# Adaptive-norm hybrid transformer layer: stick-breaking and forget-gate attention, gated output projection

A Trainium2 kernel in Tile, and a series of changes to it. Each change is traced through the code, then its result is given.

The kernel normalizes and modulates `x`, projects it to queries, keys, values and gates for eight head pairs, runs stick-breaking attention on pairs 0 to 3 and forget-gate softmax attention on pairs 4 to 7, and ends with a gated output projection, a residual and a layer norm. Each fp32 operand of the projections is split into a rounded part and a remainder (`u_hi`/`u_lo`, `whi`/`wlo`), and three matmuls per block accumulate the product in PSUM. The start phase transposes blocks of `xt` into PSUM, lets ScalarE form `u_hi` and the full value, and forms `u_lo` by subtraction while the first five projections accumulate in `acc0`. Slots come from the tagged pools `cp`, `sb` and `ps`, and waits between engines follow from the tile accesses. `manual_schedule` keeps PE (and SP during the start) in code order, and `after(...)` adds ordering edges on one engine.

## The inputs

The reference program's inputs, by name, type and shape:

~~~text
x: float32 [1, 1024, 1024]
c: float32 [1, 1024]
w_ada: float32 [1, 1024, 3072]
b_ada: float32 [1, 3072]
w_in: float32 [1, 1024, 4104]
b_f: float32 [1, 8]
w_out: float32 [1, 1024, 1024]
ln_g: float32 [1, 1024]
ln_b: float32 [1, 1024]
~~~

## The kernel

This version passes the check below.

~~~python
from contextlib import ExitStack
import concourse.bass as bass
import concourse.tile as tile
from concourse import mybir
from concourse.masks import make_identity
from concourse._compat import with_exitstack
F32 = mybir.dt.float32
F32R = mybir.dt.float32r
AF = mybir.ActivationFunctionType
ALU = mybir.AluOpType
P = 128
SEQ = 1024
D = 1024
NB = 8
NPAIR = 8
HD = 64
EPS = 1e-5
ALPHA = 2.0 ** 0.25
SCALE = HD ** -0.5
MASKED = -1.0e30
BIG = 3.0e38
@with_exitstack
def tile_hybrid_layer(
    ctx: ExitStack,
    tc: tile.TileContext,
    x: bass.AP,
    c_t: bass.AP,
    b_ss: bass.AP,
    b_gate: bass.AP,
    w_ss: bass.AP,
    w_gate: bass.AP,
    w_qkg: bass.AP,
    w_vf: bass.AP,
    w_v: bass.AP,
    b_f: bass.AP,
    w_out: bass.AP,
    ln_g: bass.AP,
    ln_b: bass.AP,
    out: bass.AP,
):
    nc = tc.nc
    cp = ctx.enter_context(tc.tile_pool(name="const", bufs=1))
    sb = ctx.enter_context(tc.tile_pool(name="sb", bufs=1))
    ps = ctx.enter_context(tc.tile_pool(name="ps", bufs=1, space=bass.MemoryType.PSUM))
    dr = ctx.enter_context(tc.tile_pool(name="dr", bufs=1, space=bass.MemoryType.DRAM))
    def big(tag, bufs, name, dt=F32, shape=None):
        return sb.tile(shape or [P, 1024], dt, tag=tag, bufs=bufs, name=name)
    def att_tile(name, dt=F32):
        return big("att", 6, name, dt)
    def pt_tile(which, name, dt=F32R, shape=None):
        return big("pth" if which == 0 else "ptl", 3, name, dt, shape)
    def acc_tile(name):
        return ps.tile([P, 512], F32, tag="acc", bufs=2, name=name)
    def pv_tile(name, other=False):
        return ps.tile([P, 512], F32, tag="fl" if other else "pv", bufs=1, name=name)
    def t_tile(name):
        return ps.tile([P, 512], F32, tag="T", bufs=2, name=name)
    def s_tile(name):
        return ps.tile([P, 2, 512], F32, tag="S", bufs=1, name=name)
    RING = 5
    WARM = (1, 0, 0, 0, 0)
    NORM_ON = {6: nc.vector, 7: nc.vector}
    FROW = 12
    SPACE = 5
    GATE = 3
    CASTS_FIRST = (2, 7)
    def after(*instructions):
        stack = ExitStack()
        for i in instructions:
            stack.enter_context(tc.issue_after(i.ins))
        return stack
    ident = cp.tile([P, P], F32, tag="ident", name="ident")
    make_identity(nc, ident)
    causal = cp.tile([P, P], F32, tag="causal", name="causal")
    nc.gpsimd.memset(causal, 0.0)
    nc.gpsimd.affine_select(out=causal, in_=causal, pattern=[[-1, P]], base=0,
                            channel_multiplier=1, compare_op=ALU.is_ge, fill=MASKED)
    ones = cp.tile([P, 1], F32, tag="ones", name="ones")
    nc.gpsimd.memset(ones, 1.0)
    half = cp.tile([P, 1], F32R, tag="half", name="half")
    nc.gpsimd.memset(half.bitcast(F32), 0.5)
    qz = [[cp.tile([P, P], F32R, tag=f"qz{h}{b}", name=f"qz{h}{b}") for b in range(2)] for h in range(2)]
    for h in range(2):
        for t in qz[h]:
            nc.gpsimd.memset(t.bitcast(F32), 0.0)
    gate = cp.tile([P, D], F32, tag="gate", name="gate")
    mhalf = cp.tile([P, 1], F32, tag="mhalf", name="mhalf")
    nc.gpsimd.memset(mhalf, -0.5)
    y_dr = dr.tile([NPAIR, P, SEQ], F32, tag="y_dr", name="y_dr")
    wo_dr = dr.tile([2, NPAIR, P, D], F32, tag="wo_dr", name="wo_dr")
    f_dr = dr.tile([8, SEQ], F32, tag="f_dr", name="f_dr")
    def raw_tile(name):
        return sb.tile([P, 528], F32, tag="wraw", bufs=2, name=name)
    def ring_w(key):
        return [sb.tile([P, 528], F32R, tag=tag, bufs=RING, name=f"{tag}_{key}") for tag in ("whi", "wlo")]
    def fetch_w(key, src, n, scale=None, home=None):
        raw = raw_tile(f"raw_{key}")[:, :n]
        nc.sync.dma_start(raw, src)
        if scale is not None:
            nc.gpsimd.tensor_tensor(raw, raw, scale, op=ALU.mult)
        hi, lo = home or ring_w(key)
        nc.gpsimd.tensor_scalar(hi[:, :n], raw, 1.0, 1.0, op0=ALU.mult, op1=ALU.mult)
        nc.gpsimd.tensor_tensor(lo[:, :n], raw, hi.bitcast(F32)[:, :n], op=ALU.subtract)
        return hi, lo
    def fetch_half(p, m, h):
        return fetch_w(f"{p}_{m}_{h}", w_qkg[p, m, h], 512)
    def fetch_m(p, m):
        return [fetch_half(p, m, h) for h in range(2)]
    E = mybir.EngineType
    start_order = tc.manual_schedule(engines={E.PE, E.SP})
    start_order.__enter__()
    c_sb = cp.tile([P, NB], F32, tag="c_sb", name="c_sb")
    nc.scalar.dma_start(c_sb, c_t)
    xt, wss_sb = [], []
    def load_x(t):
        xi = att_tile(f"x_{t}") if t < 6 else pt_tile(0, f"x_{t}", F32)
        nc.sync.dma_start(xi, x[t * P:(t + 1) * P, :])
        xt.append(xi)
    def load_ss(kb):
        t = sb.tile([P, 2, D], F32, tag="v", bufs=3, name=f"wss_{kb}")
        for a in ((0, 1), (1, 2)):
            nc.sync.dma_start(t[:, a[0]:a[1], :], w_ss[kb, :, a[0]:a[1], :])
        wss_sb.append(t)
    bss_sb = cp.tile([P, NB, 2], F32, tag="bss", name="bss_sb")
    cm = cp.tile([P, NB], F32, tag="cm", name="cm")
    sc = cp.tile([P, NB], F32, tag="sc", name="sc")
    nc.scalar.activation(cm, c_sb, AF.Sigmoid)
    nc.gpsimd.tensor_tensor(sc, cm, c_sb, op=ALU.mult)
    sc_all = s_tile("sc_all")
    for kt in range(NB):
        nc.tensor.matmul(sc_all[:, kt // 4, kt % 4 * P:][:, :P], sc[:, kt:kt + 1].to_broadcast([P, P]), ident,
                         start=True, stop=True)
    powed, joined = [None], {}
    def ln_finish(st, name, with_eps=False):
        mv = sb.tile([P, 2], F32, tag="mv", bufs=3, name=f"mv_{name}")
        joined["last"] = nc.vector.bn_aggr(mv, st)
        rs = sb.tile([P, 2], F32, tag="rs", bufs=3, name=f"rs_{name}")
        var = mv[:, 1:2]
        if not with_eps:
            var = rs[:, 0:1]
            nc.gpsimd.tensor_scalar_add(var, mv[:, 1:2], EPS)
        powed[0] = nc.gpsimd.tensor_tensor(rs[:, 0:1], var, mhalf, op=ALU.pow)
        return mv, rs
    def ln_stats(src, name):
        st = sb.tile([P, 3, 6], F32, tag="st", bufs=3, name=f"st_{name}")[:, :2, :]
        nc.vector.bn_stats(st[:, 0, :], src[:, 0:512])
        nc.vector.bn_stats(st[:, 1, :], src[:, 512:1024])
        return ln_finish(st, name)
    u_hi = [big(f"u{kb}", 1, f"uh_{kb}", F32R) for kb in range(NB)]
    u_lo = [big(f"v{kb}", 1, f"ul_{kb}", F32R) for kb in range(NB)]
    modc = cp.tile([P, NB, 2], F32, tag="modc", name="modc")
    norm = {}
    def norm_stats(t):
        mv, rs = norm[t] = ln_stats(xt[t], f"a{t}")
        joined[t] = joined.pop("last")
        if t not in NORM_ON:
            nc.gpsimd.tensor_scalar(rs[:, 1:2], mv[:, 0:1], rs[:, 0:1], -1.0, op0=ALU.mult, op1=ALU.mult)
    def norm_x(t, a=0, b=D):
        mv, rs = norm[t]
        xs = xt[t][:, a:b]
        if t in NORM_ON:
            return NORM_ON[t].tensor_scalar(xs, xs, mv[:, 0:1], rs[:, 0:1], op0=ALU.subtract, op1=ALU.mult)
        return nc.scalar.activation(xs, xs, AF.Identity, scale=rs[:, 0:1], bias=rs[:, 1:2])
    def mod_term(kb, i):
        w = wss_sb[kb][:, i, :].rearrange("p (a b) -> p a b", a=2)
        return nc.vector.tensor_tensor_reduce(out=w, in0=sc_all, in1=w, op0=ALU.mult, op1=ALU.add, scale=1.0,
                                              scalar=bss_sb[:, kb, i:i + 1], accum_out=modc[:, kb, i:i + 1])
    xT = {}
    def u_turn(kb, a=0, b=512, tp=None, tiles=None):
        tp = xT[kb, a] = tp or t_tile(f"xT_{kb}_{a}")
        for t in tiles or range(a // P, b // P):
            nc.tensor.transpose(tp[:, t * P - a:t * P - a + P], xt[t][:, kb * P:(kb + 1) * P], ident)
    def u_high(kb, a=0, b=512):
        return nc.scalar.activation(u_hi[kb][:, a:b], xT[kb, a][:, :b - a], AF.Identity,
                                    scale=modc[:, kb, 0:1], bias=modc[:, kb, 1:2])
    def u_full(kb, a=0, b=512):
        full = xT[kb, a][:, :b - a]
        return nc.scalar.activation(full, full, AF.Identity, scale=modc[:, kb, 0:1], bias=modc[:, kb, 1:2])
    def u_round(kb, a=0, b=512):
        u_high(kb, a, b)
        return u_full(kb, a, b)
    def u_rest(kb, a=0, b=512):
        return nc.vector.tensor_tensor(u_lo[kb][:, a:b], xT.pop((kb, a))[:, :b - a],
                                       u_hi[kb].bitcast(F32)[:, a:b], op=ALU.subtract)
    def evac_q(p, ch, acc, qst, heads):
        s = slice(ch * 512, ch * 512 + 512)
        for h in heads:
            r = slice(h * HD, h * HD + HD)
            o = slice((1 - h) * HD, (1 - h) * HD + HD)
            nc.scalar.activation(qst[h][r, s], acc[r, :], AF.Copy, scale=SCALE)
            nc.vector.scalar_tensor_tensor(qst[h][o, s], acc[r, :], SCALE, qst[h].bitcast(F32)[r, s],
                                           op0=ALU.mult, op1=ALU.subtract)
    def evac_k(p, ch, acc, kst, klo, heads):
        s = slice(ch * 512, ch * 512 + 512)
        for h in heads:
            r = slice(h * HD, h * HD + HD)
            o = slice((1 - h) * HD, (1 - h) * HD + HD)
            first = nc.scalar.copy(kst[h][r, s], acc[r, :])
            kf = kst[h].bitcast(F32)
            nc.sync.dma_start(kf[o, s], kf[r, s])
            if p not in CASTS_FIRST:
                last = nc.vector.tensor_tensor(klo[r, s], acc[r, :], kf[r, s], op=ALU.subtract)
        if p in CASTS_FIRST:
            for h in heads:
                r = slice(h * HD, h * HD + HD)
                last = nc.vector.tensor_tensor(klo[r, s], acc[r, :], kst[h].bitcast(F32)[r, s], op=ALU.subtract)
        return first, last
    def evac_g(p, ch, acc, sg):
        s = slice(ch * 512, ch * 512 + 512)
        nc.scalar.activation(sg[:, s], acc, AF.Tanh, scale=0.5)
        nc.vector.scalar_tensor_tensor(sg[:, s], sg[:, s], 1.0, acc, op0=ALU.add, op1=ALU.mult)
    def m_step(acc, tiles, kt, ch):
        hi, lo = tiles[kt // 4]
        c = slice((kt % 4) * P, (kt % 4) * P + P)
        s = slice(ch * 512, ch * 512 + 512)
        nc.tensor.matmul(acc, hi[:, c], u_hi[kt][:, s], start=(kt == 0), stop=False)
        nc.tensor.matmul(acc, hi[:, c], u_lo[kt][:, s], start=False, stop=False)
        nc.tensor.matmul(acc, lo[:, c], u_hi[kt][:, s], start=False, stop=(kt == NB - 1))
    qst, kst, klo, sgt, vt = {}, {}, {}, {}, {}
    def make_q(p):
        qst[p] = [big("q", 4, f"q_{p}_{h}", F32R) for h in range(2)]
    def make_k(p):
        kst[p] = [big("k", 4, f"k_{p}_{h}", F32R) for h in range(2)]
        klo[p] = big("kl", 2, f"kl_{p}", F32R)
    def make_g(p):
        sgt[p] = big("sg", 2, f"sg_{p}")
    def evac_m(p, m, ch, acc, heads=(0, 1)):
        if m == 0:
            evac_q(p, ch, acc, qst[p], heads)
        elif m == 1:
            return evac_k(p, ch, acc, kst[p], klo[p], heads)
        else:
            evac_g(p, ch, acc, sgt[p])
    def gen_m(p, m):
        tiles = fetch_m(p, m)
        yield
        (make_q, make_k, make_g)[m](p)
        for ch in ((1, 0) if m == 2 and p >= 4 else (0, 1)):
            acc = acc_tile(f"m_{p}_{m}_{ch}")
            for kt in range(NB):
                m_step(acc, tiles, kt, ch)
                if kt == NB - 1:
                    evac_m(p, m, ch, acc)
                if kt % 2 == 1:
                    yield
    fsb = cp.tile([P, 8, NB], F32, tag="fsb", name="fsb")
    flf = cp.tile([P, 1 + 8 * NB], F32, tag="flf", name="flf")
    nc.gpsimd.memset(flf[:, 0:1], 0.0)
    later = cp.tile([P, 8, NB], F32, tag="later", name="later")
    nc.gpsimd.memset(later, 1.0)
    nc.gpsimd.memset(later[:, :, 0:1], 0.0)
    def make_v(g):
        for p in (2 * g, 2 * g + 1):
            vt[p] = sb.tile([P, NB, 256], F32R, tag="v", bufs=3, name=f"v_{p}")
    v_last = []
    def v_tile(g, t, acc, quarters):
        n = 264 if g == 1 else 256
        ts_ = slice(t * P, (t + 1) * P)
        for kt in range(NB):
            hi, lo = quarters[kt // 2]
            s = slice((kt % 2) * n, (kt % 2) * n + n)
            nc.tensor.matmul(acc[:, :n], u_hi[kt][:, ts_], hi[:, s], start=(kt == 0), stop=False)
            nc.tensor.matmul(acc[:, :n], u_lo[kt][:, ts_], hi[:, s], start=False, stop=False)
            nc.tensor.matmul(acc[:, :n], u_hi[kt][:, ts_], lo[:, s], start=False, stop=(kt == NB - 1))
            if kt == 3:
                yield
        for i in range(2):
            v4 = vt[2 * g + i].rearrange("p t (x c) -> p t x c", c=HD)
            a4 = acc[:, i * P:(i + 1) * P].rearrange("p (x c) -> p x c", c=HD)
            v_last[:] = [nc.scalar.copy(v4[:, t, 0::2, :], a4),
                         nc.vector.tensor_tensor(v4[:, t, 1::2, :], a4, v4.bitcast(F32)[:, t, 0::2, :],
                                                 op=ALU.subtract)]
        if g == 1:
            nc.vector.tensor_tensor(fsb[:, :, t], acc[:, 256:264], bf_sb, op=ALU.add)
        yield
    def gen_v(g, quarters=None, tiles=range(NB)):
        n = 264 if g == 1 else 256
        if quarters is None:
            quarters = []
            for h in range(4):
                src = w_vf[h] if g == 1 else w_v[g - (g > 1), h]
                quarters.append(fetch_w(f"v{g}_{h}", src, 2 * n))
        yield
        if g:
            make_v(g)
        for t in tiles:
            yield from v_tile(g, t, acc_tile(f"v_{g}_{t}"), quarters)
    def forget_logs():
        ff = fsb.rearrange("p h t -> p (h t)")
        ab = cp.tile([P, 64], F32, tag="fab", name="fab")
        lf = flf[:, 1:]
        nc.scalar.activation(ab, ff, AF.Abs)
        nc.scalar.activation(ab, ab, AF.Sigmoid)
        nc.scalar.activation(ab, ab, AF.Ln)
        nc.gpsimd.tensor_scalar(ff, ff, 0.0, 1.0, op0=ALU.min, op1=ALU.mult)
        nc.gpsimd.tensor_tensor(lf, ff, ab, op=ALU.add)
        return lf
    def forget_rows(lf):
        scratch = att_tile("fscratch")
        tri, fr = scratch[:, :P], scratch[:64, P:2 * P]
        nc.gpsimd.memset(tri, 1.0)
        nc.gpsimd.affine_select(out=tri, in_=tri, pattern=[[1, P]], base=0,
                                channel_multiplier=-1, compare_op=ALU.is_ge, fill=0.0)
        fp = t_tile("fcum")
        nc.tensor.matmul(fp[:, 64:129], ones.to_broadcast([P, P]), flf, start=True, stop=True)
        nc.tensor.matmul(fp[:, :64], tri, lf, start=True, stop=True)
        pre = fsb.rearrange("p h t -> p (h t)")
        nc.vector.tensor_tensor_scan(pre, fp[:, 64:128], later.rearrange("p h t -> p (h t)"), initial=0.0,
                                     op0=ALU.add, op1=ALU.mult)
        fc = cp.tile([P, 64], F32, tag="fab", name="fc")
        nc.vector.scalar_tensor_tensor(fc, fp[:, :64], -1.0, pre, op0=ALU.mult, op1=ALU.subtract)
        yield
        ft = t_tile("frow")[:64, :P]
        nc.tensor.transpose(ft, fc, ident)
        nc.scalar.copy(fr, ft)
        nc.sync.dma_start(f_dr.rearrange("h (t p) -> (h t) p", p=P), fr)
        yield
    fb = {}
    def load_fb(hh):
        fb[hh] = att_tile(f"fb_{hh}")
        nc.scalar.dma_start(fb[hh], f_dr[hh:hh + 1, :].to_broadcast([P, SEQ]))
    st_w, st_pt = {}, {}
    floor, ps_causal = [], []
    zq = {}
    turn = [0, 0]
    def att_query(u):
        p, h, i = u
        zq[u] = z = qz[h][turn[h] % 2]
        turn[h] += 1
        r = slice(h * HD, h * HD + HD)
        nc.scalar.copy(z[r, :], qst[p][h].bitcast(F32)[r, i * P:i * P + P])
    def att_causal(u):
        p, h, i = u
        if p >= 4:
            f = fb[2 * (p - 4) + h]
            dg = slice(i * P, i * P + P)
            nc.vector.tensor_tensor(f[:, dg], f[:, dg], ps_causal[0][:, :P] if ps_causal else causal, op=ALU.add)
    def att_scores(u, following):
        p, h, i = u
        z = zq.pop(u)
        ke = (i + 1) * P
        ns = 1 if ke <= 512 else 2
        w = ke // ns
        qs = slice(i * P, i * P + P)
        dg = slice(ke - P, ke)
        if p >= 4:
            f = fb[2 * (p - 4) + h]
        S = s_tile(f"S_{p}_{h}_{i}")
        for s in range(ns):
            ks = slice(s * w, s * w + w)
            nc.tensor.matmul(S[:, s, :w], qst[p][h][:, qs], kst[p][h][:, ks], start=True, stop=False)
            nc.tensor.matmul(S[:, s, :w], z, klo[p][:, ks], start=False, stop=True)
        v3 = lambda a: a[:, :ke].rearrange("p (a b) -> p a b", a=ns)
        if p >= 4:
            a = att_tile(f"a_{p}_{h}_{i}")
            nm = sb.tile([P, 1], F32, tag="nm", bufs=4, name=f"nm_{p}_{h}_{i}")
            l = sb.tile([P, 1], F32, tag="l", bufs=4, name=f"l_{p}_{h}_{i}")
            rows = nc.vector.tensor_tensor_reduce(out=v3(a), in0=S[:, :ns, :w], in1=v3(f),
                                           op0=ALU.add, op1=ALU.min, scale=-1.0, scalar=BIG,
                                           accum_out=nm)
            if following:
                with after(rows):
                    att_causal(following)
            nc.scalar.activation(a[:, :ke], a[:, :ke], AF.Exp, scale=-1.0, bias=nm, accum_out=l)
            nc.vector.reciprocal(l, l)
            nc.gpsimd.tensor_scalar(a[:, :ke], a[:, :ke], l, 1.0, op0=ALU.mult, op1=ALU.mult)
            st_w[u] = a
        else:
            kp = att_tile(f"kp_{p}_{h}_{i}")
            be = att_tile(f"be_{p}_{h}_{i}")
            nc.scalar.activation(v3(kp), S[:, :ns, :w], AF.Sigmoid, scale=-1.0)
            nc.scalar.activation(v3(be), S[:, :ns, :w], AF.Sigmoid)
            n = min(ke, 512)
            rv = kp[:, ke - n:ke][:, ::-1]
            scan = nc.vector.tensor_tensor_scan(rv, rv, floor[0][:, 512 - n:][:, ::-1], initial=0.0,
                                                op0=ALU.mult, op1=ALU.max)
            if ke > n:
                rv = kp[:, :ke - n][:, ::-1]
                scan = nc.vector.tensor_tensor_scan(rv, rv, floor[0][:, 0:1].to_broadcast([P, ke - n]),
                                                    initial=kp[:, ke - n:ke - n + 1], op0=ALU.mult, op1=ALU.max)
            with after(scan):
                att_causal(following)
            nc.gpsimd.tensor_tensor(be[:, :ke - 1], be[:, :ke - 1], kp[:, 1:ke], op=ALU.mult)
            nc.gpsimd.memset(be[:, ke - 1:ke], 0.0)
            st_w[u] = be
    def att_transpose(u):
        p, h, i = u
        a = st_w.pop(u)
        j, qo = i // 2, (i % 2) * P
        for g in range((i // 4) + 1):
            n = min(4, i + 1 - 4 * g)
            if (p, h, j, g) not in st_pt:
                st_pt[p, h, j, g] = [pt_tile(x, f"pt{x}_{p}_{h}_{j}_{g}", F32R, [P, 4, 256])
                                     for x in range(2)]
            hi, lo = st_pt[p, h, j, g]
            tp = t_tile(f"T_{p}_{h}_{i}_{g}")
            for b in range(n):
                kb = 4 * g + b
                nc.tensor.transpose(tp[:, b * P:(b + 1) * P], a[:, kb * P:(kb + 1) * P], ident)
            t3 = tp[:, :n * P].rearrange("p (a b) -> p a b", a=n)
            nc.scalar.copy(hi[:, :n, qo:qo + P], t3)
            nc.vector.tensor_tensor(lo[:, :n, qo:qo + P], t3, hi.bitcast(F32)[:, :n, qo:qo + P],
                                    op=ALU.subtract)
    y_last = []
    def att_pv(p, h, j):
        acc = pv_tile(f"pv_{p}_{h}_{j}")
        last = 2 * j + 1
        def product(part, kb, m=P, start=False, stop=False):
            pt = st_pt[p, h, j, kb // 4][part]
            q0 = P if kb == last else 0
            nc.tensor.matmul(acc[:m, q0:256], vt[p][:, kb, h * P:h * P + m], pt[:, kb % 4, q0:],
                             start=start, stop=stop)
        for kb in range(max(1, last - 1)):
            product(0, kb, start=kb == 0)
        product(0, last)
        for kb in range(last - 1):
            product(1, kb, HD)
        product(1, last, HD)
        if j:
            product(1, last - 1, HD)
        product(0 if j else 1, last - 1, stop=True)
        r = slice(h * HD, h * HD + HD)
        o = slice((1 - h) * HD, (1 - h) * HD + HD)
        qs = slice(j * 256, j * 256 + 256)
        ty = sb.tile([P, 512], F32, tag="ty", bufs=2, name=f"ty_{p}_{h}_{j}")
        tm, yt = ty[:, :256], ty[:, 256:]
        nc.scalar.copy(tm[r, :], acc[o, :256])
        nc.vector.tensor_tensor(yt[r, :], acc[r, :256], tm[r, :], op=ALU.add)
        nc.gpsimd.tensor_tensor(yt[r, :], yt[r, :], sgt[p][r, qs], op=ALU.mult)
        if p == NPAIR - 1:
            if not y_last:
                y_last.extend([big("sg", 2, "y7h", F32R), big("kl", 2, "y7l", F32R)])
            yh, yl = y_last
            nc.scalar.copy(yh[r, qs], yt[r, :])
            nc.gpsimd.tensor_tensor(yl[r, qs], yt[r, :], yh.bitcast(F32)[r, qs], op=ALU.subtract)
        else:
            nc.sync.dma_start(y_dr[p, r, qs], yt[r, :])
    def chain(gens):
        for g in gens:
            yield from g
    def beside(main, side):
        for x_ in main:
            next(side, None)
            yield
        for _ in side:
            pass
    START = ((0, 0), (0, 1), (0, 2), (1, 0), (1, 1))
    NW = 4
    xt_early = t_tile("xT_early")
    acc0 = [t_tile("st_q0"), acc_tile("st_k0"), acc_tile("st_g0"), pv_tile("st_q1"), pv_tile("st_k1", True)]
    raw_w, split, split_at, used = {}, {}, {}, [0]
    raws = []
    def start_raw(n):
        if used[0] % 2 == 0:
            raws.append(big("qk"[len(raws) // 4], 4, f"raws_{len(raws)}"))
        a = used[0] % 2 * 512
        used[0] += n
        return raws[-1][:, a:a + n * 512]
    def load_w4(kb, n=1):
        raw = start_raw(n).rearrange("p (m c) -> p m c", m=NW)
        src = w_qkg.rearrange("p m h k c -> (p m) h k c")[0:NW, kb // 4, :, kb % 4 * P:(kb % 4 + n) * P]
        nc.sync.dma_start(raw, src.rearrange("m k c -> k m c"))
        for d in range(n):
            raw_w["k", kb + d] = raw[:, :, d * P:(d + 1) * P]
    def load_w1(h):
        raw = w1_raw.pop(h)
        nc.sync.dma_start(raw, w_qkg[START[NW][0], START[NW][1], h])
        raw_w["h", h] = raw.rearrange("p (m c) -> p m c", m=4)
    def start_split(key):
        n = len(split)
        if n < RING:
            hi, lo = ring_w(f"st{n}")
        else:
            home = (pt_tile(1, f"hw_{n}") if n < RING + 3 else pt_tile(0, f"hw_{n}") if n == RING + 3
                    else big("sg", 2, f"hw_{n}", F32R))
            hi, lo = home[:, :512], home[:, 512:]
        split[key] = hi, lo
        h3, l3 = (t[:, :512].rearrange("p (m c) -> p m c", m=4) for t in (hi, lo))
        first = nc.gpsimd.tensor_scalar(h3, raw_w[key], 1.0, 1.0, op0=ALU.mult, op1=ALU.mult) if key == ("k", 0) \
            else nc.scalar.copy(h3, raw_w[key])
        split_at[key] = (first,
                         nc.gpsimd.tensor_tensor(l3, raw_w[key], h3.bitcast(F32), op=ALU.subtract))
    def start_steps(ns, accs, kb, a=0, b=512, parts=(0, 1)):
        s = slice(a, b)
        w = {}
        for n in ns:
            hi, lo = split[("k", kb) if n < NW else ("h", kb // 4)]
            at = n if n < NW else kb % 4
            w[n] = hi[:, at * P:at * P + P], lo[:, at * P:at * P + P]
        if 0 in parts:
            turns = [(n, x) for n in ns for x in range(2)] if kb > 2 else [(n, x) for x in range(2) for n in ns]
            for n, x in turns:
                nc.tensor.matmul(accs[n], w[n][x], u_hi[kb][:, s], start=(kb == 0 and x == 0), stop=False)
        if 1 in parts:
            for n in ns:
                nc.tensor.matmul(accs[n], w[n][0], u_lo[kb][:, s], start=False, stop=(kb == NB - 1))
    def busy(n):
        for _ in range(n):
            nc.tensor.matmul(acc0[NW].rearrange("p (a b) -> p a b", a=4), ident,
                             ident.rearrange("p (a b) -> p a b", a=1).to_broadcast([P, 4, P]),
                             start=True, stop=True)
    nc.scalar.dma_start(bss_sb, b_ss)
    for t in range(4):
        load_x(t)
    load_ss(0)
    load_w4(0)
    load_ss(1)
    load_w4(1)
    w1_raw = {h: start_raw(1) for h in range(2)}
    load_w1(0)
    load_ss(2)
    load_w4(2, 2)
    load_w1(1)
    busy(WARM[0])
    for t in range(4):
        norm_stats(t)
        if t:
            norm_x(t - 1)
        if t == 1:
            nc.gpsimd.tensor_scalar_add(bss_sb[:, :, 0], bss_sb[:, :, 0], 1.0)
    FIRST = 256
    norm_x(3, 0, FIRST)
    for i in range(2):
        mod_term(0, i)
    load_ss(3)
    for t in range(4):
        u_turn(0, tp=xt_early, tiles=(t,))
        u_turn(1, tp=acc0[NW], tiles=(t,))
        busy(WARM[1 + t])
    start_split(("k", 0))
    u_high(0)
    lo0 = sb.tile([P, 512], F32, tag="ty", bufs=2, name="u_first")
    rounded = nc.scalar.activation(lo0, xT.pop((0, 0))[:, :512], AF.Identity, scale=modc[:, 0, 0:1], bias=modc[:, 0, 1:2])
    nc.gpsimd.tensor_tensor(u_lo[0][:, :512], lo0, u_hi[0].bitcast(F32)[:, :512], op=ALU.subtract)
    mod_term(1, 0)
    mod_term(1, 1)
    with after(rounded):
        norm_x(3, FIRST, D)
    start_split(("k", 1))
    load_ss(4)
    load_w4(4, 2)
    for p in range(2):
        make_q(p)
        make_k(p)
    ALL = range(NW + 1)
    v0_w, v0_raw = {}, {}
    spare = big("sg", 2, "v0_w2", F32R)
    v0_home = {2: (spare[:, :512], spare[:, 512:]),
               3: [sb.tile([P, 512], F32R, tag="ty", bufs=2, name=f"v0_w3_{x}") for x in range(2)]}
    def v0_load(n):
        if n == 0:
            home = sb.tile([P, 4, 512], F32R, tag="v", bufs=3, name="v0_home")
            v0_home.update({m: (home[:, 2 * m], home[:, 2 * m + 1]) for m in range(2)})
        v0_raw[n] = start_raw(1)
        nc.sync.dma_start(v0_raw[n], w_v[0, n])
    def v0_split(n):
        hi, lo = v0_w[n] = v0_home[n]
        nc.scalar.copy(hi, v0_raw[n])
        nc.gpsimd.tensor_tensor(lo, v0_raw[n], hi.bitcast(F32), op=ALU.subtract)
    for kb in range(NB):
        last = kb == NB - 1
        if last:
            start_steps(ALL[:2], acc0, kb)
            for n in range(2):
                evac_m(*START[n], 0, acc0[n])
            start_steps(ALL[2:], acc0, kb)
            break
        start_steps(ALL[:4], acc0, kb, parts=(0,))
        if kb:
            u_turn(kb + 1, tp=xt_early)
        with after(split_at["k", kb + 1][0]):
            high = u_high(kb + 1)
        if kb == 0:
            with after(high):
                start_split(("h", 0))
            high = split_at["h", 0][0]
        with after(high):
            full = u_full(kb + 1)
        sums = [mod_term(kb + 2, 0)] if kb + 2 < NB else [joined[4]]
        with after(*sums):
            rest = u_rest(kb + 1)
        if kb + 2 < NB:
            with after(rest):
                mod_term(kb + 2, 1)
        if kb == 0:
            start_steps(ALL[:4], acc0, kb, parts=(1,))
        else:
            if kb == 1:
                start_steps(ALL[4:], acc0, 0)
            start_steps(ALL[4:], acc0, kb, parts=(0,))
            start_steps(ALL, acc0, kb, parts=(1,))
        if kb + 2 < NB:
            with after(*([full] if kb == 1 else [])):
                start_split(("k", kb + 2))
        if kb == 2:
            start_split(("h", 1))
        if kb + 5 < NB:
            load_ss(kb + 5)
            if kb == 0:
                load_w4(6, 2)
        if kb == 2:
            for n in range(2):
                v0_load(n)
            load_x(4)
            for n in range(2, 4):
                v0_load(n)
            for t in range(5, NB):
                load_x(t)
        if kb == 5:
            with after(*split_at["k", NB - 1]):
                for n in range(4):
                    v0_split(n)
            norm_stats(4)
            norm_stats(5)
            norm_x(4)
        if kb == 6:
            with after(rest):
                for t in (6, 7):
                    norm_stats(t)
            make_v(0)
    wg = {}
    def load_gate(kt):
        wg[kt] = att_tile(f"wg_{kt}")
        nc.sync.dma_start(wg[kt], w_gate[kt])
    def gate_term(kt, h):
        s = slice(h * 512, h * 512 + 512)
        if kt == 0:
            nc.gpsimd.tensor_scalar(gate[:, s], wg[kt][:, s], sc[:, 0:1], 1.0, op0=ALU.mult, op1=ALU.mult)
        else:
            nc.gpsimd.tensor_scalar(wg[kt][:, s], wg[kt][:, s], sc[:, kt:kt + 1], 1.0, op0=ALU.mult, op1=ALU.mult)
            nc.gpsimd.tensor_tensor(gate[:, s], gate[:, s], wg[kt][:, s], op=ALU.add)
    def gen_gate():
        parts = [pt_tile(0, f"gate_{x}") for x in range(2)]
        nc.scalar.copy(parts[0], gate)
        nc.gpsimd.tensor_tensor(parts[1], gate, parts[0].bitcast(F32), op=ALU.subtract)
        for _ in range(GATE):
            yield
        for h in range(2):
            s = slice(h * 512, h * 512 + 512)
            gp = t_tile(f"gate_{h}")
            for part in range(2):
                nc.tensor.matmul(gp, half.to_broadcast([P, P]), parts[part][:, s], start=(part == 0), stop=(part == 1))
            nc.vector.scalar_tensor_tensor(gate[:, s], bg[:, s], 0.5, gp, op0=ALU.mult, op1=ALU.add)
            yield
    def late_round(kb):
        u_turn(kb, 512, 1024)
        return u_round(kb, 512, 1024), u_rest(kb, 512, 1024)
    make_g(0)
    late_acc = s_tile("st_late")
    def v_first(t, acc):
        for _ in v_tile(0, t, acc, v0_w):
            pass
    v_first(0, late_acc[:, 0, :])
    with after(*v_last):
        for t in (5, 6, 7):
            norm_x(t)
    v_first(1, t_tile("v_0_1"))
    v_first(2, late_acc[:, 1, :])
    late_round(0)
    rounded = late_round(1)
    v_first(3, acc_tile("v_0_3"))
    acc1 = [late_acc[:, 0, :], late_acc[:, 1, :]]
    evacs = [(2, 0), (3, 0), (3, 1), (4, 0), (4, 1)]
    for kb in range(NB):
        if kb + 2 < NB:
            rounded = late_round(kb + 2)
        start_steps(range(2), acc1, kb, 512, 1024)
        if kb < 4:
            load_gate(kb)
            gate_term(kb, 0)
            gate_term(kb, 1)
        if kb == 3:
            v0_w.update((n, fetch_w(f"v0_{n}b", w_v[0, n], 512)) for n in (2, 3))
            for kt in range(4, NB):
                load_gate(kt)
                gate_term(kt, 0)
                gate_term(kt, 1)
            bg = pt_tile(1, "bg", F32)
            nc.sync.dma_start(bg, b_gate.to_broadcast([P, D]))
        if kb < len(evacs):
            n, h = evacs[kb]
            with after(*rounded):
                evac_m(*START[n], 0, acc0[n], (h,))
    acc1 += [pv_tile("st_g0b", True), pv_tile("st_q1b"), acc_tile("st_k1b")]
    for n in range(5):
        if n >= 2:
            for kb in range(NB):
                start_steps((n,), acc1, kb, 512, 1024)
        last_evac = evac_m(*START[n], 1, acc1[n])
        if n == 2:
            floor.append(ps.tile([P, 512], F32, tag="fl", bufs=1, name="floor"))
            nc.vector.memset(floor[0][:, :512 - P], 0.0)
            nc.scalar.copy(floor[0][:, 512 - P:], ident)
    bf_sb = cp.tile([P, 8], F32, tag="bf", name="bf_sb")
    nc.sync.dma_start(bf_sb, b_f.to_broadcast([P, 8]))
    start_order.__exit__(None, None, None)
    pe_order = tc.manual_schedule(engines={E.PE})
    pe_order.__enter__()
    def gen_forget():
        logs = forget_logs()
        for _ in range(FROW):
            yield
        yield from forget_rows(logs)
    wo = {}
    def load_wo(pr):
        hi = big(f"u{pr}", 1, f"woh_{pr}", F32R)
        lo = big(f"v{pr}", 1, f"wol_{pr}", F32R)
        nc.sync.dma_start(hi.bitcast(F32), wo_dr[0, pr])
        nc.sync.dma_start(lo.bitcast(F32), wo_dr[1, pr])
        wo[pr] = (hi, lo)
    def gen_split_out():
        for pr in range(NPAIR):
            for h in range(2):
                s = slice(h * 512, h * 512 + 512)
                hi, lo = fetch_w(f"o{pr}_{h}", w_out[pr * P:(pr + 1) * P, s], 512, gate[:, s])
                nc.sync.dma_start(wo_dr[0, pr, :, s], hi.bitcast(F32)[:, :512])
                nc.sync.dma_start(wo_dr[1, pr, :, s], lo.bitcast(F32)[:, :512])
                for _ in range(SPACE):
                    yield
    lgb = {}
    def load_ln():
        lgb[0] = sb.tile([P, 2, D], F32, tag="v", bufs=3, name="lngb")
        nc.sync.dma_start(lgb[0][:, 0, :], ln_g.to_broadcast([P, D]))
        nc.sync.dma_start(lgb[0][:, 1, :], ln_b.to_broadcast([P, D]))
    ps_ln = []
    def ln_to_psum():
        both = s_tile("ps_gain")
        ps_ln.append([both[:, c, :] for c in range(2)])
        ps_ln.append([t_tile(f"ps_bias_{c}") for c in range(2)])
        for i in range(2):
            for c in range(2):
                nc.scalar.copy(ps_ln[i][c], lgb[0][:, i, c * 512:c * 512 + 512])
    y_t = {}
    def load_y(t):
        ts_ = slice(t * P, (t + 1) * P)
        for p0, n in ((0, 4), (4, 3)):
            raw = raw_tile(f"yr_{t}_{p0}")[:, :n * P]
            nc.sync.dma_start(raw.rearrange("p (a q) -> p a q", q=P),
                              y_dr[p0:p0 + n, :, ts_].rearrange("a p q -> p a q"))
            hi, lo = y_t[t, p0 // 4] = ring_w(f"y_{t}_{p0}")
            nc.gpsimd.tensor_scalar(hi[:, :n * P], raw, 1.0, 1.0, op0=ALU.mult, op1=ALU.mult)
            nc.gpsimd.tensor_tensor(lo[:, :n * P], raw, hi.bitcast(F32)[:, :n * P], op=ALU.subtract)
    o_acc = {}
    OUT_ORDER = (6, 7, 4, 5, 2, 3, 0, 1)
    def groups(t):
        return ((0, 512), (512, 768), (768, 1024)) if t == OUT_ORDER[-1] else ((0, 512), (512, 1024))
    def o_step(t, h, pr):
        if pr == 0:
            o_acc[t, h] = acc_tile(f"o_{t}_{h}")
        acc = o_acc[t, h]
        if pr == NPAIR - 1:
            yh, yl = (v[:, t * P:(t + 1) * P] for v in y_last)
        else:
            yh, yl = (v[:, pr % 4 * P:][:, :P] for v in y_t[t, pr // 4])
        hi, lo = wo[pr]
        s = slice(*groups(t)[h])
        acc = acc[:, :s.stop - s.start]
        nc.tensor.matmul(acc, yh, hi[:, s], start=(pr == 0), stop=False)
        nc.tensor.matmul(acc, yl, hi[:, s], start=False, stop=False)
        nc.tensor.matmul(acc, yh, lo[:, s], start=False, stop=(pr == NPAIR - 1))
    res = {}
    def o_half(t, h):
        ts_ = slice(t * P, (t + 1) * P)
        s = slice(*groups(t)[h])
        ng = len(groups(t))
        if h == 0:
            xr = big("k", 4, f"xr_{t}")
            nc.sync.dma_start(xr, x[ts_, :])
            res[t] = (att_tile(f"r_{t}"), xr, sb.tile([P, 3, 6], F32, tag="st", bufs=3, name=f"st_b{t}")[:, :ng, :])
        r, xr, st = res[t]
        nc.vector.scalar_tensor_tensor(r[:, s], xr[:, s], ALPHA, o_acc[t, h][:, :s.stop - s.start],
                                       op0=ALU.mult, op1=ALU.add)
        nc.vector.bn_stats(st[:, h, :], r[:, s])
        final = t == OUT_ORDER[-1]
        if final and h == 0:
            nc.gpsimd.tensor_scalar_add(st[:, 0, 2:3], st[:, 0, 2:3], EPS * D)
        if h == ng - 1:
            mv, rs = ln_finish(st, f"b{t}", with_eps=final)
            cuts = ((0, 512), (512, 832)) if t == OUT_ORDER[-1] else ((0, 512), (512, 1024))
            for a, b in cuts:
                gain, bias = ((ps_ln[i][a // 512][:, :b - a] for i in range(2)) if ps_ln else
                              (lgb[0][:, i, a:b] for i in range(2)))
                nc.vector.scalar_tensor_tensor(r[:, a:b], r[:, a:b], mv[:, 0:1], gain,
                                               op0=ALU.subtract, op1=ALU.mult)
                nc.vector.scalar_tensor_tensor(r[:, a:b], r[:, a:b], rs[:, 0:1], bias,
                                               op0=ALU.mult, op1=ALU.add)
                nc.sync.dma_start(out[ts_, a:b], r[:, a:b])
            if t == OUT_ORDER[-1]:
                e = slice(832, 1024)
                nc.gpsimd.tensor_scalar(rs[:, 1:2], mv[:, 0:1], rs[:, 0:1], -1.0, op0=ALU.mult, op1=ALU.mult)
                nc.scalar.activation(r[:, e], r[:, e], AF.Identity, scale=rs[:, 0:1], bias=rs[:, 1:2])
                nc.gpsimd.tensor_tensor(r[:, e], r[:, e], lgb[0][:, 0, e], op=ALU.mult)
                nc.vector.tensor_tensor(r[:, e], r[:, e], ps_ln[1][1][:, 832 - 512:], op=ALU.add)
                nc.sync.dma_start(out[ts_, e], r[:, e])
    def gen_out_first(t):
        for h in range(2):
            for pr in range(NPAIR - 1):
                o_step(t, h, pr)
                yield
    def gen_out_last(t):
        for h in range(2):
            o_step(t, h, NPAIR - 1)
            o_half(t, h)
            yield
    def gen_out(t):
        for h in range(len(groups(t))):
            for pr in range(NPAIR):
                o_step(t, h, pr)
                if pr == NPAIR - 1:
                    o_half(t, h)
                yield
    def gen_last_g(p):
        tiles = fetch_m(p, 2)
        yield
        make_g(p)
        accs = [acc_tile(f"m_{p}_2_{ch}") for ch in range(2)]
        for kt in range(NB):
            for ch in (1, 0):
                m_step(accs[ch], tiles, kt, ch)
            if kt == NB - 1:
                for ch in (1, 0):
                    evac_m(p, 2, ch, accs[ch])
            load_wo(kt)
            yield
    fillers = chain([
        beside(chain([gen_v(0, v0_w, range(4, NB)), gen_m(1, 2)]), gen_gate()),
        gen_m(2, 0), gen_m(2, 1), gen_v(1),
        beside(chain([gen_m(2, 2), gen_m(3, 0), gen_m(3, 1), gen_m(3, 2)]), gen_forget()),
        gen_m(4, 0), gen_m(4, 1), gen_v(2),
        beside(chain([gen_m(4, 2), gen_m(5, 0), gen_m(5, 1), gen_m(5, 2),
                      gen_m(6, 0), gen_m(6, 1), gen_v(3), gen_m(6, 2),
                      gen_m(7, 0), gen_m(7, 1)]), gen_split_out()),
        gen_last_g(7),
    ])
    FILL = (18, 36, 34, 34, 36, 36, 29, 8)
    LEAD = 2
    LAG = 2
    W0 = 100.0
    OUT0 = 4
    TAIL = (2, 2, 2, 2, 2, 2, 4, 4, 4, 4, 8)
    G7 = 6
    YLOAD = (6, 9, 12, 14, 16)
    done = [0]
    def fill(want):
        while done[0] < want:
            done[0] += 1
            next(fillers, None)
    def order(p):
        if p < 4:
            return [(p, h, i) for h in range(2) for i in range(NB)]
        if p < NPAIR - 1:
            return [(p, h, i) for h in range(2) for i in reversed(range(NB))]
        return [(p, h, i + d) for i in reversed(range(0, NB, 2)) for h in range(2) for d in (1, 0)]
    units = [u for p in range(NPAIR) for u in order(p)]
    want = [0.0]
    for p in range(NPAIR):
        size = [W0 + u[2] + 1 for u in order(p)]
        if p == NPAIR - 1:
            size = [1] * G7 + [0] * (16 - G7)
        for w in size:
            for _ in range(2):
                want.append(want[-1] + FILL[p] * w / (2 * sum(size)))
    want += [want[-1]] * 16
    seen = set()
    ready = []
    LAST = 16 * (NPAIR - 1)
    tail = chain([gen_out_first(6), gen_out_last(6)] + [gen_out(t) for t in OUT_ORDER[1:]])
    for k in range(len(units) + LAG + 1):
        if k < len(units):
            if k == 16 * 4 - 1:
                load_fb(0)
                load_fb(1)
            if k == 0:
                att_query(units[0])
            with after(*last_evac if k == 0 else ()):
                att_scores(units[k], units[k + 1] if k + 1 < len(units) else None)
            if k == 16 * 4 - 1:
                ps_causal.append(ps.tile([P, 512], F32, tag="fl", bufs=1, name="ps_causal"))
                nc.scalar.copy(ps_causal[0][:, :P], causal)
            if k + 1 < len(units):
                att_query(units[k + 1])
            p, h, i = units[k]
            if 4 <= p < NPAIR - 1 and i == 0:
                load_fb(2 * (p - 4) + h + 2)
        fill(want[2 * k + LEAD + 1])
        while ready:
            att_pv(*ready.pop(0))
        if LAG <= k < len(units) + LAG:
            u = units[k - LAG]
            att_transpose(u)
            seen.add(u)
            if (u[0], u[1], u[2] ^ 1) in seen:
                ready.append((u[0], u[1], u[2] // 2))
        fill(want[2 * k + LEAD + 2])
        if k >= LAST + OUT0:
            for _ in range(TAIL[min(k - LAST - OUT0, len(TAIL) - 1)]):
                next(tail, None)
        if k == LAST:
            load_y(6)
            load_ln()
        for i, d in enumerate(YLOAD):
            if k == LAST + d:
                load_y(OUT_ORDER[i + 1])
    for t in OUT_ORDER[1 + len(YLOAD):]:
        load_y(t)
    ln_to_psum()
    for _ in tail:
        pass
    pe_order.__exit__(None, None, None)
_OUTS = [((1024, 1024), 'float32')]
def _layout(i):
    import numpy as np
    w_ada, b_ada, w_in, w_out = (np.asarray(i[k])[0] for k in ('w_ada', 'b_ada', 'w_in', 'w_out'))
    a = {}
    a['x'] = np.asarray(i['x'])[0]
    a['c_t'] = np.asarray(i['c']).reshape(8, 128).T
    a['b_ss'] = np.stack([b_ada[1024:2048].reshape(8, 128), b_ada[:1024].reshape(8, 128)], 2).transpose(1, 0, 2)
    a['b_gate'] = b_ada[None, 2048:]
    ss = np.stack([w_ada[:, 1024:2048], w_ada[:, :1024]], 0).reshape(2, 1024, 8, 128)
    a['w_ss'] = ss.transpose(2, 3, 0, 1)
    a['w_gate'] = w_ada[:, 2048:].reshape(8, 128, 1024)
    base = {'q': (2056, 0), 'k': (2568, 512), 'v': (3080, 1024), 'g': (3592, 1536)}
    def cols(n, p):
        o = base[n][p // 4] + (p % 4) * 128
        return w_in[:, o:o + 128]
    m = np.stack([np.stack([cols(n, p) for n in 'qkg'], 0) for p in range(8)], 0)
    a['w_qkg'] = m.reshape(8, 3, 2, 4, 128, 128).transpose(0, 1, 2, 4, 3, 5).reshape(8, 3, 2, 128, 512)
    def quarter(w):
        n = w.shape[1]
        return w.reshape(4, 2, 128, n).transpose(0, 2, 1, 3).reshape(4, 128, 2 * n)
    v = [np.concatenate([cols('v', 2 * g), cols('v', 2 * g + 1)], 1) for g in range(4)]
    a['w_vf'] = quarter(np.concatenate([v[1], w_in[:, 2048:2056]], 1))
    a['w_v'] = np.stack([quarter(v[g]) for g in (0, 2, 3)], 0)
    a['b_f'] = np.asarray(i['b_f'])
    a['w_out'] = np.concatenate([w_out[512:], w_out[:512]], 0)
    a['ln_g'] = np.asarray(i['ln_g'])
    a['ln_b'] = np.asarray(i['ln_b'])
    return a
def kernel(**inputs):
    import numpy as _np
    import concourse.bacc as _bacc
    import concourse.tile as _tile
    from concourse import mybir as _mybir
    from concourse.bass_utils import run_bass_kernel_spmd as _run
    nc = _bacc.Bacc("TRN2", target_bir_lowering=False, num_devices=1, dynamic_dma_scratch_size=2048)
    arrays, args = {}, []
    for name, v in _layout(inputs).items():
        a = _np.ascontiguousarray(v)
        arrays[f"in_{name}_dram"] = a
        args.append(nc.dram_tensor(f"in_{name}_dram", a.shape, _mybir.dt.from_np(a.dtype), kind="ExternalInput").ap())
    for i, (shape, dtype) in enumerate(_OUTS):
        dt = _mybir.dt.from_np(_np.dtype(dtype))
        args.append(nc.dram_tensor(f"out_{i}_dram", shape, dt, kind="ExternalOutput").ap())
    with _tile.TileContext(nc, schedule_with_timeline_sim=True) as tc:
        tile_hybrid_layer(tc, *args)
    r = _run(nc, [arrays], core_ids=[0])
    return r.results[0]["out_0_dram"].reshape(1, 1024, 1024)
~~~

## The check

Each version is built for the chip and then run in the instruction-level simulator with its race detector on. The run must end, and the outputs must be finite and agree with the reference within bounds. A version can fail by a data race (a PSUM bank conflict among them), a semaphore race, a deadlock, NaN or inf, wrong values, a read of memory that it has not written, or a refusal by the build. The simulator fills memory that was never written with NaN and refuses most reads of bytes that still belong to an earlier tile. Tile gives a tile its slot at its first write; tiles of one tag take their slots in the order in which the code first writes them, while other ready work may be reordered; a deadlock over slots is found when the kernel is built.

## Change 1, to the kernel above

~~~diff
--- before.py
+++ after.py
@@ -58,7 +58,7 @@
     def s_tile(name):
         return ps.tile([P, 2, 512], F32, tag="S", bufs=1, name=name)
     RING = 5
-    WARM = (1, 0, 0, 0, 0)
+    WARM = (1, 1, 0, 0, 0)
     NORM_ON = {6: nc.vector, 7: nc.vector}
     FROW = 12
     SPACE = 5
@@ -463,7 +463,7 @@
         for d in range(n):
             raw_w["k", kb + d] = raw[:, :, d * P:(d + 1) * P]
     def load_w1(h):
-        raw = w1_raw.pop(h)
+        raw = start_raw(1)
         nc.sync.dma_start(raw, w_qkg[START[NW][0], START[NW][1], h])
         raw_w["h", h] = raw.rearrange("p (m c) -> p m c", m=4)
     def start_split(key):
@@ -488,7 +488,7 @@
             at = n if n < NW else kb % 4
             w[n] = hi[:, at * P:at * P + P], lo[:, at * P:at * P + P]
         if 0 in parts:
-            turns = [(n, x) for n in ns for x in range(2)] if kb > 2 else [(n, x) for x in range(2) for n in ns]
+            turns = [(n, x) for n in ns for x in range(2)] if kb else [(n, x) for x in range(2) for n in ns]
             for n, x in turns:
                 nc.tensor.matmul(accs[n], w[n][x], u_hi[kb][:, s], start=(kb == 0 and x == 0), stop=False)
         if 1 in parts:
@@ -506,11 +506,10 @@
     load_w4(0)
     load_ss(1)
     load_w4(1)
-    w1_raw = {h: start_raw(1) for h in range(2)}
     load_w1(0)
     load_ss(2)
+    load_w1(1)
     load_w4(2, 2)
-    load_w1(1)
     busy(WARM[0])
     for t in range(4):
         norm_stats(t)
@@ -566,8 +565,7 @@
             start_steps(ALL[2:], acc0, kb)
             break
         start_steps(ALL[:4], acc0, kb, parts=(0,))
-        if kb:
-            u_turn(kb + 1, tp=xt_early)
+        u_turn(kb + 1, tp=xt_early if kb else acc0[NW])
         with after(split_at["k", kb + 1][0]):
             high = u_high(kb + 1)
         if kb == 0:
@@ -575,7 +573,7 @@
                 start_split(("h", 0))
             high = split_at["h", 0][0]
         with after(high):
-            full = u_full(kb + 1)
+            u_full(kb + 1)
         sums = [mod_term(kb + 2, 0)] if kb + 2 < NB else [joined[4]]
         with after(*sums):
             rest = u_rest(kb + 1)
@@ -590,8 +588,7 @@
             start_steps(ALL[4:], acc0, kb, parts=(0,))
             start_steps(ALL, acc0, kb, parts=(1,))
         if kb + 2 < NB:
-            with after(*([full] if kb == 1 else [])):
-                start_split(("k", kb + 2))
+            start_split(("k", kb + 2))
         if kb == 2:
             start_split(("h", 1))
         if kb + 5 < NB:
~~~

The change adds a `busy` matmul after the first early transposes, repeats `u_turn(1)` inside the loop, has `load_w1` take its own buffer ahead of `load_w4(2, 2)`, reorders some matmuls and drops one ordering edge. Two things are to be checked: whether `acc0[NW]` holds all four transposed blocks when `u_high(1)` reads it, and whether `start_raw` gives each load a region of its own.

`WARM[1]` is now 1, so after tile 0 is transposed `busy` writes identities with `start=True` over all 512 columns of `acc0[NW]`, and block 0 of the early `u_turn(1)` is lost. At `kb == 0` the loop calls `u_turn` without `tiles`, so `range(0, 4)` rewrites columns 0 to 511. `manual_schedule` keeps PE in code order. `xt` columns 128 to 255 are already normalized, since `norm_x(0)` to `norm_x(2)` cover whole rows and `norm_x(3, 0, FIRST)` covers 0 to 255 of `xt[3]`. `u_high(1)` comes after these writes and waits for them, so it reads four transposed blocks.

`load_w4(0)` and `load_w4(1)` take the halves of `raws_0`, the two `load_w1` calls those of `raws_1`. `used[0]` is then 4, so `load_w4(2, 2)` opens `raws_2` at offset 0 and gets all 1024 columns. Every region is separate.

The new `turns` keep x=0 before x=1 for each accumulator, and each accumulator has its own bank. The dropped edge only queued a copy from `raws_2` to a `whi` tile behind `u_full(2)`, which touches `xt_early`.

Verdict: it passes the check.

Result: the version passed the check.

## Change 2, on top of change 1

~~~diff
--- before.py
+++ after.py
@@ -524,15 +524,13 @@
     load_ss(3)
     for t in range(4):
         u_turn(0, tp=xt_early, tiles=(t,))
-        u_turn(1, tp=acc0[NW], tiles=(t,))
         busy(WARM[1 + t])
     start_split(("k", 0))
-    u_high(0)
-    lo0 = sb.tile([P, 512], F32, tag="ty", bufs=2, name="u_first")
-    rounded = nc.scalar.activation(lo0, xT.pop((0, 0))[:, :512], AF.Identity, scale=modc[:, 0, 0:1], bias=modc[:, 0, 1:2])
-    nc.gpsimd.tensor_tensor(u_lo[0][:, :512], lo0, u_hi[0].bitcast(F32)[:, :512], op=ALU.subtract)
-    mod_term(1, 0)
-    mod_term(1, 1)
+    rounded = u_round(0)
+    with after(mod_term(1, 0)):
+        rest = u_rest(0)
+    with after(rest):
+        mod_term(1, 1)
     with after(rounded):
         norm_x(3, FIRST, D)
     start_split(("k", 1))
~~~

The change drops the early `u_turn(1)` and the `u_first` tile, and forms `u_lo[0]` through `u_round(0)` and `u_rest(0)`, with ordering edges around `mod_term(1, 0)` and `mod_term(1, 1)`. Two things are to be checked: whether `u_rest(0)` has read `xt_early` before `u_turn(2)` overwrites it, and whether the loop's `u_turn(1)` fills `acc0[NW]` completely before `u_high(1)` reads it.

`u_round(0)` runs `u_high(0)` and then `u_full(0)`, which rewrites `xt_early` in place with the fp32 value. `u_rest(0)` subtracts `u_hi[0]` from it into `u_lo[0]`. The next writer of `xt_early` is `u_turn(2)` at `kb == 1`. Before it on PE, at `kb == 0`, stand the `parts=(1,)` matmuls, which read `u_lo[0]` and so wait for `u_rest(0)`. PE is held in code order, and the Trainium skill's page "TensorE: Matmul & The Clock Gate" says matmuls start and complete in program order. The read is therefore over before the overwrite. The two edges only place `u_rest(0)` between `mod_term(1, 0)` and `mod_term(1, 1)` on VectorE; neither `mod_term` feeds block 0, so no circle forms.

Until the loop, `acc0[NW]` holds only the identities from `busy`. At `kb == 0`, `u_turn(kb + 1, tp=xt_early if kb else acc0[NW])` has no `tiles`, so four transposes cover columns 0 to 511 and set `xT[1, 0]`. Their source columns 128 to 255 were normalized by `norm_x(0)` to `norm_x(2)` and `norm_x(3, 0, FIRST)`. `u_high(1)` follows and waits for all four.

Verdict: it passes the check.

Result: the version passed the check.

## Change 3, to the kernel above

~~~diff
--- before.py
+++ after.py
@@ -566,8 +566,7 @@
             start_steps(ALL[2:], acc0, kb)
             break
         start_steps(ALL[:4], acc0, kb, parts=(0,))
-        if kb:
-            u_turn(kb + 1, tp=xt_early)
+        u_turn(kb + 1, tp=xt_early if kb else acc0[NW])
         with after(split_at["k", kb + 1][0]):
             high = u_high(kb + 1)
         if kb == 0:
~~~

The change makes the loop call `u_turn(kb + 1)` at `kb == 0` too, transposing block 1 of `xt` into `acc0[NW]` a second time. Two things are to be checked: whether columns 128 to 255 of `xt[0]` to `xt[3]` hold the same normalized values at both transposes, and whether `u_high(1)` and `u_full(1)` access `acc0[NW]` only after the second one.

`norm_x(0)`, `norm_x(1)` and `norm_x(2)` normalize whole rows before the first transposes, and `norm_x(3, 0, FIRST)` does columns 0 to 255 of `xt[3]`. Between the two transposes the only write to these tiles is `norm_x(3, FIRST, D)`, which touches columns 256 to 1023. Block 1 is columns 128 to 255, so both transposes take the same values.

The early calls write the four column blocks of `acc0[NW]` one tile at a time, and `WARM[1]` to `WARM[4]` are 0, so no `busy` matmul follows them. Of the two transposed tiles, only `xt_early` is read before the loop, through `u_high(0)` and the `lo0` activation. At `kb == 0` the second `u_turn(1)` has no `tiles` and rewrites columns 0 to 511; transposes overwrite, as the reuse of `xt_early` for blocks 0 and 2 to 7 requires. `u_high(1)` and the in-place `u_full(1)` are coded after it and wait for those writes. The matmuls that next claim `acc0[NW]`, `start_steps(ALL[4:], acc0, 0)`, come at `kb == 1`, after `u_rest(1)` has read it.

Verdict: it passes the check.

Result: the version passed the check.

## Change 4, to the kernel above

~~~diff
--- before.py
+++ after.py
@@ -590,8 +590,7 @@
             start_steps(ALL[4:], acc0, kb, parts=(0,))
             start_steps(ALL, acc0, kb, parts=(1,))
         if kb + 2 < NB:
-            with after(*([full] if kb == 1 else [])):
-                start_split(("k", kb + 2))
+            start_split(("k", kb + 2))
         if kb == 2:
             start_split(("h", 1))
         if kb + 5 < NB:
~~~

The change removes the edge that queued the instructions of `start_split(("k", 3))` behind `u_full(2)` on its engine. Two things are to be checked: whether the copy in `start_split(("k", 3))` and `u_full(2)` touch disjoint buffers, so that either order gives the same values, and whether the `whi` and `wlo` slots are still first written in an order that lets the build finish.

At `kb == 1` the copy in `start_split(("k", 3))` reads `raw_w["k", 3]`, columns 128 to 255 of each of the four groups that `load_w4(2, 2)` put in one `raws` tile, and writes a `whi` tile. `u_full(2)` reads and writes `xt_early` in PSUM and takes its scale and bias from `modc[:, 2, :]`. No byte is common, so ScalarE may run either first with the same values. The removed edge bound only ScalarE work; the subtraction into `wlo` is on GpSimd and still waits for the copy. At `kb == 2`, `u_high(3)` still queues behind the copy, whose own input comes from a DMA, so no circle arises.

`len(split)` numbers the splits `("k", 0)`, `("k", 1)`, `("h", 0)`, `("k", 2)`, `("k", 3)` as 0 to 4. With `RING = 5` there are five `whi` and five `wlo` slots, so each of these tiles takes an unused slot and waits for no release. Within a tag the first writes keep code order without the edge, and `("k", 4)` goes to `pt_tile(1, ...)`. The build finds no slot that cannot be granted.

Verdict: it passes the check.

Result: the version passed the check.

## Change 5, on top of change 4

~~~diff
--- before.py
+++ after.py
@@ -545,8 +545,9 @@
     ALL = range(NW + 1)
     v0_w, v0_raw = {}, {}
     spare = big("sg", 2, "v0_w2", F32R)
+    home3 = big("gate", 1, "v0_w3", F32R)
     v0_home = {2: (spare[:, :512], spare[:, 512:]),
-               3: [sb.tile([P, 512], F32R, tag="ty", bufs=2, name=f"v0_w3_{x}") for x in range(2)]}
+               3: [home3[:, x * 512:x * 512 + 512] for x in range(2)]}
     def v0_load(n):
         if n == 0:
             home = sb.tile([P, 4, 512], F32R, tag="v", bufs=3, name="v0_home")
@@ -566,8 +567,7 @@
             start_steps(ALL[2:], acc0, kb)
             break
         start_steps(ALL[:4], acc0, kb, parts=(0,))
-        if kb:
-            u_turn(kb + 1, tp=xt_early)
+        u_turn(kb + 1, tp=xt_early if kb else acc0[NW])
         with after(split_at["k", kb + 1][0]):
             high = u_high(kb + 1)
         if kb == 0:
@@ -575,7 +575,7 @@
                 start_split(("h", 0))
             high = split_at["h", 0][0]
         with after(high):
-            full = u_full(kb + 1)
+            u_full(kb + 1)
         sums = [mod_term(kb + 2, 0)] if kb + 2 < NB else [joined[4]]
         with after(*sums):
             rest = u_rest(kb + 1)
~~~

The change moves the home of `v0_w[3]` from two `ty` tiles to one new `sb` tile tagged `gate`, repeats `u_turn(1)` into `acc0[NW]` at `kb == 0`, and stops binding `full`. Two things are to be checked: whether `acc0[NW]` holds the complete transposes when `u_high(1)` reads it, and whether SBUF has room for the `gate` slot beside every other tag.

The early `u_turn(1, tp=acc0[NW], tiles=(t,))` calls fill all four blocks, `WARM[1]` to `WARM[4]` are 0, and the loop's `u_turn` at `kb == 0` rewrites columns 0 to 511 before `u_high(1)`. PE keeps code order, so `acc0[NW]` is complete. No remaining line of the loop needs the name `full`.

`big("gate", 1, ...)` opens a new tag in `sb`; the `gate` in `cp` is another pool, so no slot is shared. It adds 4,096 bytes per partition. `ty` keeps its two slots for `u_first` and `att_pv`. In bytes, `sb` holds `att` and `v` 49,152, `pth` and `ptl` 24,576, `u0`–`u7` and `v0`–`v7` 65,536, `q` and `k` 32,768, `kl` and `sg` 16,384, `ty` 4,096, `wraw`, `whi` and `wlo` 25,344, and the small tiles, padded to 32 bytes, 736. With the new slot that is 222,688.

`cp` takes 8,576, together 231,264. The Trainium skill's page "SBUF — State Buffer" gives 224 KiB, 229,376 bytes, per partition, before any DMA scratch. The pool `sb` cannot be placed, and the build stops.

Verdict: the build refuses it.

Result: the version was refused by the build.

~~~text
ValueError: Not enough space for pool "sb" with 217.46875 kb per partition, max_allocated=0 in MemoryType.SB. There was 213.46875 kb per partition left
  Pool allocated at kernel.py:43
  line 954, in kernel: tile_hybrid_layer(tc, *args)
~~~
